# A change to a kernel

A Trainium2 kernel in Tile for eight cores. Each change is traced through the code before it is run; then its result is given, and at the end why.

## The inputs

From the reference program:

~~~python
D_MODEL = 1024
BATCH = 1
SEQ = 1024
DEPTH = 1
D_A = 2 * D_MODEL
CHUNK = 128
G_A = D_A // 128
N_HEADS_B = 8
HEAD_DIM_B = 128
D_B = N_HEADS_B * HEAD_DIM_B
PATTERNS = ((128, 1), (512, 4), (2048, 16))
N_SIDE = 64
BLK = 64
NEG = -1e30
EPS = 1e-6
SPLIT_WIDTHS = (D_A, D_A, D_A, D_B, D_B, D_B, D_B, D_MODEL, D_MODEL)
N_IN = sum(SPLIT_WIDTHS)
SPLIT_OFFS = tuple(int(o) for o in np.cumsum(SPLIT_WIDTHS)[:-1])
kernel_name = "hybrid_gmlp_dilated_attn_encoder"
_first_inputs = setup_float32
_narrow_inputs = setup_float32
_drawn_inputs = setup_float32
def setup_float32(seed: int = 0) -> dict:
    key = jax.random.key(0)
    ks = jax.random.split(key, 14)
    f32 = jnp.float32
    nrm = lambda k, shape, scale: jax.random.normal(k, shape, f32) * scale
    return {
        "x": jax.random.normal(ks[0], (BATCH, SEQ, D_MODEL), f32),
        "w_in": nrm(ks[1], (DEPTH, D_MODEL, N_IN), D_MODEL ** -0.5),
        "b_gate": nrm(ks[2], (DEPTH, 2 * D_MODEL), 0.02),
        "g_pre": 1.0 + nrm(ks[3], (DEPTH, D_MODEL), 0.02),
        "g_post": 1.0 + nrm(ks[4], (DEPTH, D_MODEL), 0.02),
        "sgu_ln_g": 1.0 + nrm(ks[5], (DEPTH, D_A), 0.02),
        "sgu_ln_b": nrm(ks[6], (DEPTH, D_A), 0.02),
        "w_spatial": nrm(ks[7], (DEPTH, G_A, CHUNK, CHUNK), CHUNK ** -0.5),
        "b_spatial": 1.0 + nrm(ks[8], (DEPTH, G_A, CHUNK), 0.1),
        "w_proj_a": nrm(ks[9], (DEPTH, D_A, D_MODEL), D_A ** -0.5),
        "w_proj_b": nrm(ks[10], (DEPTH, D_B, D_MODEL), D_B ** -0.5),
        "w_out": nrm(ks[11], (DEPTH, D_MODEL, D_MODEL), D_MODEL ** -0.5),
    }
def setup_float32(seed=0):
    import zlib
    import numpy as np
    out = dict(_first_inputs(seed))
    spreads = {}
    factors = {}
    for name, (base, spread) in spreads.items():
        noise = np.random.default_rng([zlib.crc32(name.encode()), seed]).standard_normal(out[name].shape)
        drawn = base * np.exp(spread * noise) if base else spread * noise
        out[name] = __import__('jax').numpy.asarray(drawn.astype(out[name].dtype))
    for name, factor in factors.items():
        out[name] = (out[name] * factor).astype(out[name].dtype)
    return out
def setup_float32(seed=0):
    out = dict(_narrow_inputs(seed))
    wider = {'b_gate': 11.25, 'g_post': 4.57, 'sgu_ln_g': 6.56, 'sgu_ln_b': 6.38}
    for name, times in wider.items():
        mean = out[name].mean()
        out[name] = (mean + times * (out[name] - mean)).astype(out[name].dtype)
    return out
def setup_float32(seed=0):
    import zlib
    import numpy as np
    out = dict(_drawn_inputs(seed))
    spreads = {}
    factors = {}
    for name, (base, spread) in spreads.items():
        noise = np.random.default_rng([zlib.crc32(name.encode()), seed]).standard_normal(out[name].shape)
        drawn = base * np.exp(spread * noise) if base else spread * noise
        out[name] = __import__('jax').numpy.asarray(drawn.astype(out[name].dtype))
    for name, factor in factors.items():
        out[name] = (out[name] * factor).astype(out[name].dtype)
    return out
def setup_inputs():
    return {k: jnp.asarray(v).astype(jnp.bfloat16) for k, v in setup_float32(0).items()}
~~~

## The kernel

This version passes the check below.

~~~python
import math
import numpy as np
import concourse.bass as bass
from concourse import mybir
from concourse.kernels.custom_comms.operand import DstId, remote_transfer
from concourse.libnrt import (
    PhysicalAddress,
    get_dma_mask_from_physical,
    logical_to_physical_core_id,
)
from concourse.kernels.custom_comms.mesh import (
    tile_mesh_allgather_device,
    tile_mesh_alltoall_device,
)
BF = mybir.dt.bfloat16
F32 = mybir.dt.float32
AF = mybir.ActivationFunctionType
OP = mybir.AluOpType
GROUPS = [list(range(8))]
D, S, NH = 1024, 1024, 8
DA = 2048
EPS = 1e-6
NTB = 480
TW = 3 * 256 + NTB
ET = mybir.EngineType
def input_shard_spec():
    a8 = ("core_a", "core_b", "hbm")
    return {
        "sgu_ln_g": (None, a8),
        "sgu_ln_b": (None, a8),
        "w_spatial": (None, a8, None, None),
        "b_spatial": (None, a8, None),
    }
def bias_tables():
    row = np.arange(128)
    tq = (4 * (row % 32) + row // 32)[:, None]
    w = np.arange(256)[None, :]
    d = np.abs(w - 64 - tq)
    n = np.abs(np.arange(NTB)[None, :] - 224 - (row % 32)[:, None])
    cnt = (n <= 64).astype(np.float64) + (n % 4 == 0)
    out = np.empty((NH, 128, TW), np.float32)
    for h in range(NH):
        slope = 2.0 ** (-8.0 * (h + 1) / NH)
        for v, ok in enumerate((w >= 64, w >= 0, w < 192)):
            out[h, :, 256 * v:256 * (v + 1)] = np.where((d <= 64) & ok, -slope * d, -1e30)
        out[h, :, 768:] = np.where(cnt > 0, -slope * 4 * n + np.log(np.maximum(cnt, 1)), -1e30)
    return out
def rank0_route(arm):
    rank = arm.logical % 8
    dst = logical_to_physical_core_id(arm.logical - rank, arm.node_id_4, trn_type="TRN2")
    pa = PhysicalAddress.from_phys(dst)
    return rank, pa.rid, pa.pnc, get_dma_mask_from_physical(arm.pa.phys, dst)
def kernel(tc, ins, outs):
    nc = tc.nc
    V, A, P, T, SP = nc.vector, nc.scalar, nc.gpsimd, nc.tensor, nc.sync
    x = ins["x"][0]
    w_in = ins["w_in"][0]
    out = outs[0][0]
    tabs = nc.inline_tensor(bias_tables(), name="attn_bias")
    ident = nc.inline_tensor(np.eye(128, dtype=np.float32), name="ident")
    pid = nc.partition_id()
    with (
        tc.sbuf_pool(name="c", bufs=1) as c,
        tc.sbuf_pool(name="w2", bufs=2) as w2,
        tc.sbuf_pool(name="w3", bufs=3) as w3,
        tc.psum_pool(name="mm", bufs=6) as pm,
        tc.psum_pool(name="ps", bufs=2) as pss,
        tc.manual_schedule(engines={ET.PE, ET.Activation, ET.DVE}),
    ):
        A.preload_act_table_set("natural_log_exp_and_others")
        idf = c.tile([128, 128], F32, name="idf")
        A.dma_start(idf[:], ident[:, :])
        xall = c.tile([128, 8, 1024], BF, name="xall", tag="xall")
        xs = [xall[:, b, :] for b in range(8)]
        wi = w_in.rearrange("(p k) n -> p k n", p=128)
        def wload(name, off, width, **kw):
            t = c.tile([128, 4, 2, width], BF, name=name, **kw)
            SP.dma_start(t[:].rearrange("p j e n -> p (j e) n"), wi[:, :, bass.ds(pid * width + off, width)])
            return t
        def xload(b):
            SP.dma_start(xs[b], x[128 * b:128 * (b + 1), :])
        xload(0)
        g_pre = c.tile([128, 1024], BF, name="g_pre", tag="gpost")
        SP.dma_start(g_pre[:], ins["g_pre"][0:1, :].broadcast_to([128, 1024]))
        xload(1)
        w_va = wload("w_va", DA, 256)
        for b in range(2, 8):
            xload(b)
        w_u = wload("w_u", 0, 256)
        w_qk = c.tile([128, 2, 4, 2, 128], BF, name="w_qk")
        w_vz = c.tile([128, 2, 4, 2, 128], BF, name="w_vz")
        w_q, w_k, w_vb, w_zb = w_qk[:, 0], w_qk[:, 1], w_vz[:, 0], w_vz[:, 1]
        def hload(t, o):
            SP.dma_start(t.rearrange("p j e n -> p (j e) n"), wi[:, :, bass.ds(pid * 128 + 3 * DA + 1024 * o, 128)])
        hload(w_k, 1)
        hload(w_q, 0)
        hload(w_vb, 2)
        bias = c.tile([128, TW], F32, name="bias")
        SP.dma_start(bias[:], tabs[bass.ds(pid, 1), :, :].rearrange("o p x -> (o p) x"))
        w_z = wload("w_z", 2 * DA, 256)
        hload(w_zb, 3)
        ws = c.tile([128, 2, 128], BF, name="ws")
        SP.dma_start(ws[:], ins["w_spatial"][0].rearrange("g p q -> p g q"))
        bs = c.tile([1, 2, 128], BF, name="bs")
        SP.dma_start(bs[:], ins["b_spatial"][0:1, :, :])
        lng = c.tile([128, 256], BF, name="lng")
        SP.dma_start(lng[:], ins["sgu_ln_g"][0:1, :].broadcast_to([128, 256]))
        lnb = c.tile([128, 256], BF, name="lnb")
        SP.dma_start(lnb[:], ins["sgu_ln_b"][0:1, :].broadcast_to([128, 256]))
        bg = c.tile([128, 16], BF, name="bg")
        SP.dma_start(bg[:], ins["b_gate"][0].rearrange("(m p) -> p m", p=128), allow_slow_non_contiguous=True)
        w_gs, wpa, wpbs, wos = [], [], [], []
        def late(lst, name, tag, shape, src):
            t = c.tile(shape, BF, name=name, tag=tag)
            A.dma_start(t[:], src)
            lst.append(t)
        def ld_g(i):
            o = 3 * DA + 4 * 1024 + 512 * i
            late(w_gs, f"w_g{i}", f"w_g{i}", [128, 8, 512], wi[:, :, o:o + 512])
        def ld_pa(i):
            late(wpa, f"wpa{i}", f"wpa{i}", [128, 4, 1024], ins["w_proj_a"][0].rearrange("(k p) n -> p k n", p=128)[:, 4 * i:4 * i + 4, :])
        def ld_pb(i):
            late(wpbs, f"wpb{i}", ["w_va", "w_u", "w_qk", "w_z"][i], [128, 2, 1024],
                 ins["w_proj_b"][0].rearrange("(k p) n -> p k n", p=128)[:, 2 * i:2 * i + 2, :])
        def ld_o(i):
            late(wos, f"wo{i}", f"w_g{i}", [128, 4, 1024], ins["w_out"][0].rearrange("(k p) n -> p k n", p=128)[:, 4 * i:4 * i + 4, :])
        xown = c.tile([128, 1024], BF, name="xown")
        SP.dma_start(xown[:], x[bass.ds(pid * 128, 128), :])
        zero = c.tile([128, 512], BF, name="zero")
        V.memset(zero[:], 0.0)
        epsc = c.tile([128, 1], F32, name="epsc")
        V.memset(epsc[:], EPS)
        lhalf = c.tile([128, 1], F32, name="lhalf")
        V.memset(lhalf[:], math.log(0.5))
        ones = c.tile([1, 128], BF, name="ones")
        V.memset(ones[:], 1.0)
        bgh = c.tile([128, 16], F32, name="bgh")
        P.tensor_scalar(bgh[:], bg[:], 0.5, None, OP.mult)
        idb = c.tile([128, 128], BF, name="idb")
        P.tensor_copy(idb[:], idf[:])
        pw = pm.tile([128, 512], F32, name="mm")
        for i in range(11):
            T.matmul(pw[:], zero[:, 0:128], zero[:], start=True, stop=True)
        xT = c.tile([128, 4, 1024, 2], BF, name="xT")
        xTf = xT[:].rearrange("p j t e -> p j (t e)").bitcast(F32)
        vg = c.tile([128, 8, 256], BF, name="vg")
        vb = c.tile([128, 8, 128], BF, name="vb")
        st = c.tile([128, 8, 2], F32, name="st")
        junk = c.tile([128, 1024], BF, name="junk", tag="ya")
        ss = c.tile([128, 8], F32, name="ss")
        rr = c.tile([128, 8], F32, name="rr")
        def rms(b):
            A.activation(junk[:], xs[b], AF.Square, accum_out=ss[:, b:b + 1])
            A.activation(rr[:, b:b + 1], ss[:, b:b + 1], AF.Ln, bias=epsc[:], scale=1.0 / D)
            A.activation(rr[:, b:b + 1], rr[:, b:b + 1], AF.Exp, scale=-0.5)
        xn, pt = {}, {}
        def gmul(b, eng):
            xn[b] = w3.tile([128, 1024], BF, name="xnp" if eng is P else "xnv")
            eng.tensor_tensor(xn[b][:], xs[b], g_pre[:], OP.mult)
        def xnorm(b):
            V.tensor_scalar(xn[b][:], xn[b][:], rr[:, b:b + 1], None, OP.mult)
        def trans(b):
            pt[b] = pss.tile([128, 4, 128], F32, name="big")
            for j in range(4):
                T.transpose(pt[b][:, j, :], xn[b][:].bitcast(F32).rearrange("t (p j) -> t j p", j=4)[:, j, :], idf[:])
        def evac(b, eng):
            o = xTf[:, :, 128 * b:128 * (b + 1)]
            if eng is V:
                V.tensor_copy(o, pt[b][:])
            else:
                A.copy(o, pt[b][:])
        pvs = {}
        def v_a(b):
            if b % 2 == 0:
                pvs[b // 2] = pm.tile([128, 2, 256], F32, name="mm")
            pv = pvs[b // 2][:, b % 2, :]
            for j in range(4):
                for e in range(2):
                    T.matmul(pv, xT[:, j, 128 * b:128 * (b + 1), e], w_va[:, j, e, :],
                             start=(b % 2 == 0 and j + e == 0), stop=(j + e == 4), skip_group_check=True)
        def v_out(i):
            A.activation(vg[:, 2 * i:2 * i + 2, :], pvs[i][:], AF.Gelu_apprx_tanh)
        def v_stat(b):
            s6 = w2.tile([128, 6], F32, name="s6")
            V.bn_stats(s6[:], vg[:, b, :])
            V.bn_aggr(st[:, b, :], s6[:])
        for b in range(8):
            rms(b)
        for b in (3, 5, 7):
            gmul(b, P)
        gmul(0, V)
        xnorm(0)
        trans(0)
        gmul(1, V)
        evac(0, V)
        xnorm(1)
        v_a(0)
        trans(1)
        gmul(2, V)
        evac(1, V)
        v_a(1)
        xnorm(2)
        for b in range(2, 8):
            trans(b)
            if b < 7:
                xnorm(b + 1)
            evac(b, V)
            if b in (2, 4):
                gmul(b + 2, V)
            if b >= 3:
                v_a(b - 1)
        v_a(7)
        for i in range(4):
            v_out(i)
            v_stat(2 * i)
            v_stat(2 * i + 1)
        m2 = c.tile([128, 8], F32, name="m2")
        V.tensor_tensor(m2[:], st[:, :, 0], st[:, :, 0], OP.mult)
        V.tensor_tensor(st[:, :, 1], st[:, :, 1], m2[:], OP.add)
        sta = c.tile([128, 8, 16], F32, name="sta")
        tile_mesh_allgather_device(
            tc, sta[:], st[:].rearrange("p b s -> p (b s)"), "R p f -> S p R f", replica_groups=GROUPS
        )
        xTo = c.tile([128, 4, 128, 2], BF, name="xTo")
        V.tensor_copy(
            xTo[:].rearrange("p j t e -> p j (t e)"),
            xT[:].rearrange("p j t e -> p j (t e)")[:, :, bass.ds(pid * 256, 256)],
        )
        def proj(w, m, h):
            p = pm.tile([128, 512], F32, name="mm")
            for j in range(4):
                for e in range(2):
                    T.matmul(
                        p[:], w[:, j, e, 128 * m:128 * (m + 1)], xT[:, j, 512 * h:512 * (h + 1), e],
                        start=(j + e == 0), stop=(j == 3 and e == 1),
                    )
            return p
        uz = c.tile([128, 2, 1024], BF, name="uz")
        zb = c.tile([128, 1024], BF, name="zb")
        for m in range(2):
            for h in range(2):
                p = proj(w_u, m, h)
                A.activation(uz[:, m, 512 * h:512 * (h + 1)], p[:], AF.Gelu_apprx_tanh)
                ld_g(2 * m + h)
        sum2 = c.tile([128, 16], F32, name="sum2")
        V.tensor_reduce(sum2[:], sta[:].rearrange("p r f -> p f r"), axis=mybir.AxisListType.X, op=OP.add)
        V.tensor_scalar(sum2[:], sum2[:], 0.125, None, OP.mult)
        mv = sum2[:].rearrange("p (b s) -> p b s", s=2)
        var = c.tile([128, 8], F32, name="var")
        V.tensor_tensor(var[:], mv[:, :, 0], mv[:, :, 0], OP.mult)
        V.tensor_tensor(var[:], mv[:, :, 1], var[:], OP.subtract)
        V.tensor_scalar(var[:], var[:], 0.0, EPS, OP.max, OP.add)
        A.preload_act_table_set("natural_log_exp_and_others")
        rstd = c.tile([128, 8], F32, name="rstd")
        A.activation(rstd[:], var[:], AF.Ln)
        A.activation(rstd[:], rstd[:], AF.Exp, scale=-0.5)
        for b in range(8):
            V.tensor_scalar(vg[:, b, :], vg[:, b, :], mv[:, b, 0:1], rstd[:, b:b + 1], OP.subtract, OP.mult)
        V.tensor_tensor(vg[:], vg[:], lng[:].unsqueeze(1).broadcast_to([128, 8, 256]), OP.mult)
        V.tensor_tensor(vg[:], vg[:], lnb[:].unsqueeze(1).broadcast_to([128, 8, 256]), OP.add)
        wsT = c.tile([128, 2, 128], BF, name="wsT")
        for g in range(2):
            p = pm.tile([128, 128], BF, name="mm")
            T.transpose(p[:], ws[:, g, :], idb[:])
            V.tensor_copy(wsT[:, g, :], p[:])
        qT = c.tile([128, 8, 4, 32], BF, name="qT")
        kT = c.tile([128, 1152], BF, name="kT")
        kc = c.tile([128, 4, 256], BF, name="kc")
        V.memset(kT[:, 0:64], 0.0)
        V.memset(kT[:, 1088:1152], 0.0)
        for h in range(2):
            p = proj(w_k, 0, h)
            A.copy(kT[:, 64 + 512 * h:64 + 512 * (h + 1)], p[:])
            V.tensor_copy(kc[:, :, 128 * h:128 * (h + 1)], p[:].rearrange("e (n r) -> e r n", r=4))
            ld_pa(h)
        for h in range(2):
            p = proj(w_q, 0, h)
            A.mul(qT[:, 4 * h:4 * h + 4, :, :], p[:].rearrange("e (b n r) -> e b r n", b=4, r=4), 128 ** -0.5)
            ld_pa(2 + h)
        A.preload_act_table_set("exp_and_others")
        PT = c.tile([128, 8, 4, 128], BF, name="PT", tag="xall")
        vbc = c.tile([128, 2, 4, 128], BF, name="vbc")
        vd = nc.dram_tensor("vd", [1024, 128], BF)
        mns, prs, ls, pss_ = {}, {}, {}, {}
        def scores(b):
            ps = pss_[b] = pss.tile([128, 512], F32, name="big")
            T.matmul(ps[:, 0:256], qT[:, b, :, :].rearrange("e r n -> e (r n)"), kT[:, 128 * b:128 * b + 256],
                     start=True, stop=True, skip_group_check=True)
            for r in range(4):
                T.matmul(ps[32 * r:32 * (r + 1), 256:512], qT[:, b, r, :], kc[:, r, :],
                         start=True, stop=True, skip_group_check=True, tile_position=(0, 32 * r))
        def smax(b):
            ps = pss_[b]
            sb = w2.tile([128, 512], F32, name="sb")
            mx = w2.tile([128, 2], F32, name="mx")
            v = 256 * (0 if b == 0 else 2 if b == 7 else 1)
            o = 768 + 224 - 32 * b
            V.tensor_tensor_reduce(sb[:, 0:256], ps[:, 0:256], bias[:, v:v + 256], -1.0, 3e38, OP.add, OP.min, mx[:, 0:1])
            V.tensor_tensor_reduce(sb[:, 256:512], ps[:, 256:512], bias[:, o:o + 256], -1.0, mx[:, 0:1], OP.add, OP.min, mx[:, 1:2])
            pr = prs[b] = w2.tile([128, 512], BF, name="pr")
            ls[b] = w2.tile([128, 1], F32, name="l")
            A.activation(pr[:], sb[:], AF.Exp, bias=mx[:, 1:2], scale=-1.0, accum_out=ls[b][:])
        dgs = {}
        def snorm(b):
            rl = w2.tile([128, 1], F32, name="rl")
            V.reciprocal(rl[:], ls[b][:])
            dgs[b] = w2.tile([128, 128], BF, name="dg")
            V.tensor_scalar(dgs[b][:], idb[:], rl[:], None, OP.mult)
        def ptrans(b):
            pt = pm.tile([128, 4, 128], F32, name="mm")
            for i in range(4):
                T.matmul(pt[:, i, :], prs[b][:, 128 * i:128 * (i + 1)], dgs[b][:], start=True, stop=True, skip_group_check=True)
            A.copy(PT[:, b, :, :], pt[:])
        def vb_half(h):
            p = pm.tile([128, 4, 128], F32, name="mm")
            for q in range(4):
                i = 4 * h + q
                for j in range(4):
                    for e in range(2):
                        kw = dict(start=(q + j + e == 0), stop=(j == 3 and e == 1), skip_group_check=True)
                        if i < 7:
                            T.matmul(p[:, q, :], xT[:, j, 64 + 128 * i:192 + 128 * i, e], w_vb[:, j, e, :], **kw)
                        else:
                            T.matmul(p[0:64, q, :], xT[:, j, 960:1024, e], w_vb[:, j, e, :], tile_position=(0, 0), **kw)
                            T.matmul(p[64:128, q, :], xT[:, j, 0:64, e], w_vb[:, j, e, :], tile_position=(0, 64), **kw)
            V.tensor_copy(vb[:, 4 * h:4 * h + 4, :], p[:])
        def z_step(m, h):
            hs = slice(512 * h, 512 * (h + 1))
            p = proj(w_z, m, h)
            th = w2.tile([128, 512], BF, name="th")
            A.activation(th[:], p[:], AF.Tanh, scale=0.5)
            def rest():
                zs = w2.tile([128, 512], BF, name="zs")
                V.scalar_tensor_tensor(zs[:], th[:], 1.0, p[:], OP.add, OP.mult)
                V.tensor_tensor(uz[:, m, hs], uz[:, m, hs], zs[:], OP.mult)
            return rest
        def zb_step(h):
            p = proj(w_zb, 0, h)
            th = w2.tile([128, 512], BF, name="th")
            A.activation(th[:], p[:], AF.Tanh, scale=0.5)
            return lambda: V.scalar_tensor_tensor(zb[:, 512 * h:512 * (h + 1)], th[:], 1.0, p[:], OP.add, OP.mult)
        gate = c.tile([128, 16, 128], BF, name="gate")
        def g_step(m4):
            p = pm.tile([128, 4, 128], F32, name="mm")
            for mm in range(4):
                for j in range(4):
                    for e in range(2):
                        T.matmul(p[:, mm, :], w_gs[m4][:, 2 * j + e, 128 * mm:128 * (mm + 1)], xTo[:, j, :, e],
                                 start=(j + e == 0), stop=(j == 3 and e == 1))
            for mm in range(4):
                m = 4 * m4 + mm
                A.activation(gate[:, m, :], p[:, mm, :], AF.Tanh, bias=bgh[:, m:m + 1], scale=0.5)
        ya = c.tile([128, 8, 2, 128], BF, name="ya")
        yaT = c.tile([128, 8, 2, 128], BF, name="yaT")
        def sgu():
            for g in range(2):
                for h in range(2):
                    p = pm.tile([128, 512], F32, name="mm")
                    T.matmul(p[:].rearrange("p (r t) -> p r t", r=4), ones[:], bs[:, g, :].unsqueeze(1).broadcast_to([1, 4, 128]), start=True, stop=False, skip_group_check=True)
                    for q in range(4):
                        b = 4 * h + q
                        T.matmul(p[:, 128 * q:128 * (q + 1)], vg[:, b, 128 * g:128 * (g + 1)], wsT[:, g, :],
                                 start=False, stop=(q == 3), skip_group_check=True)
                    V.scalar_tensor_tensor(
                        ya[:, 4 * h:4 * h + 4, g, :], p[:].rearrange("p (b t) -> p b t", b=4), 0.5,
                        uz[:, g, 512 * h:512 * (h + 1)].rearrange("p (b t) -> p b t", b=4), OP.mult, OP.mult,
                    )
            tile_mesh_alltoall_device(
                tc, yaT[:].rearrange("p r i t -> p r (i t)"), ya[:].rearrange("p r i t -> p r (i t)"), replica_groups=GROUPS
            )
        fill = [lambda: z_step(0, 0), lambda: z_step(0, 1), lambda: z_step(1, 0), lambda: z_step(1, 1),
                lambda: zb_step(0), lambda: zb_step(1), lambda: g_step(0), lambda: g_step(1)]
        vb_half(0)
        scores(0)
        scores(1)
        smax(0)
        vb_half(1)
        SP.dma_start(vd[64:960, :].rearrange("(i p) e -> p i e", p=128), vb[:, 0:7, :])
        SP.dma_start(vd[960:1024, :], vb[0:64, 7, :])
        SP.dma_start(vd[0:64, :], vb[64:128, 7, :])
        for i in range(2):
            SP.dma_start(vbc[:, i, :, :], vd[512 * i:512 * (i + 1), :].rearrange("(p r) e -> p r e", r=4))
        rest = None
        for b in range(8):
            snorm(b)
            if b < 7:
                smax(b + 1)
            if rest:
                rest()
            rest = fill[b]()
            ptrans(b)
            if b < 6:
                scores(b + 2)
            if b < 3:
                ld_pb(b)
            if b == 5:
                sgu()
        ld_pb(3)
        gpost = c.tile([128, 1024], BF, name="gpost")
        A.dma_start(gpost[:], ins["g_post"][0:1, :].broadcast_to([128, 1024]))
        g_step(2)
        yb = c.tile([128, 1024], BF, name="yb")
        for h in range(2):
            p = pm.tile([128, 4, 4, 32], F32, name="mm")
            for q in range(4):
                b = 4 * h + q
                for i in range(2):
                    T.matmul(p[:, q, :, :].rearrange("e r n -> e (r n)"), vb[:, (b - 1 + i) % 8, :], PT[:, b, i, :],
                             start=(q + i == 0), stop=False, skip_group_check=True)
            for r in range(4):
                for i in range(2):
                    T.matmul(p[:, :, r, :], vbc[:, i, r, :], PT[:, 4 * h:4 * h + 4, 2 + i, 32 * r:32 * (r + 1)],
                             start=False, stop=(r + i == 4), skip_group_check=True)
            for q in range(4):
                b = 4 * h + q
                tok = lambda t: t[:, 128 * b:128 * (b + 1)].rearrange("e (n r) -> e r n", r=4)
                V.scalar_tensor_tensor(tok(yb), p[:, q, :, :], 0.5, tok(zb), OP.mult, OP.mult)
        ybT = c.tile([128, 8, 128], BF, name="ybT")
        tile_mesh_alltoall_device(
            tc, ybT[:], yb[:].rearrange("p (r t) -> p r t", r=8), replica_groups=GROUPS
        )
        g_step(3)
        ld_o(0)
        ld_o(1)
        A.preload_act_table_set("natural_log_exp_and_others")
        mT = c.tile([128, 8, 128], BF, name="mT")
        ta = c.tile([128, 8, 128], F32, name="ta", tag="f4")
        for h in range(2):
            q = slice(4 * h, 4 * h + 4)
            psA = pm.tile([128, 4, 128], F32, name="mm")
            for m in range(4):
                o = 128 * (4 * h + m)
                for k in range(16):
                    T.matmul(psA[:, m, :], wpa[k // 4][:, k % 4, o:o + 128], yaT[:, k // 2, k % 2, :], start=(k == 0), stop=(k == 15))
            V.scalar_tensor_tensor(ta[:, q, :], gate[:, q, :], 1.0, psA[:], OP.add, OP.mult)
        for h in range(2):
            q = slice(4 * h, 4 * h + 4)
            psB = pm.tile([128, 4, 128], F32, name="mm")
            for m in range(4):
                o = 128 * (4 * h + m)
                for k in range(8):
                    T.matmul(psB[:, m, :], wpbs[k // 2][:, k % 2, o:o + 128], ybT[:, k, :], start=(k == 0), stop=(k == 7))
            tb = w2.tile([128, 4, 128], F32, name="tb", tag="sb")
            V.scalar_tensor_tensor(tb[:], gate[:, 8 + 4 * h:12 + 4 * h, :], 1.0, psB[:], OP.add, OP.mult)
            V.tensor_tensor(mT[:, q, :], ta[:, q, :], tb[:], OP.add)
        po = [pss.tile([128, 512], F32, name="big") for h in range(2)]
        junk3 = c.tile([128, 1024], BF, name="junk3", tag="ya")
        s2 = c.tile([128, 2], F32, name="s2")
        yg = c.tile([128, 1024], F32, name="yg", tag="f4")
        for kk in range(2):
            for h in range(2):
                for k in range(4 * kk, 4 * kk + 4):
                    T.matmul(po[h][:], mT[:, k, :], wos[k // 4][:, k % 4, 512 * h:512 * (h + 1)], start=(k == 0), stop=(k == 7))
        for h in range(2):
            hs = slice(512 * h, 512 * (h + 1))
            A.activation(junk3[:, hs], po[h][:], AF.Square, accum_out=s2[:, h:h + 1])
            V.tensor_tensor(yg[:, hs], po[h][:], gpost[:, hs], OP.mult)
        sq = c.tile([128, 1], F32, name="sq")
        V.tensor_tensor(sq[:], s2[:, 0:1], s2[:, 1:2], OP.add)
        A.activation(sq[:], sq[:], AF.Ln, bias=epsc[:], scale=0.25 / D)
        A.activation(sq[:], sq[:], AF.Exp, bias=lhalf[:], scale=-0.5)
        fin = c.tile([128, 1024], BF, name="fin")
        allo = c.tile([128, 8, 1024], BF, name="allo", tag="xall")
        for h in range(2):
            hs = slice(512 * h, 512 * (h + 1))
            V.scalar_tensor_tensor(fin[:, hs], yg[:, hs], sq[:], xown[:, hs], OP.mult, OP.add)
        with tc.collective(replica_groups=GROUPS, shared_outs=[allo[:]], sems=2) as cc:
            for arm in tc.SwitchCoreId([ET.Pool], n=256):
                rank, rid, pnc, mask = rank0_route(arm)
                if rank == 0:
                    cc.wait_entry_barrier(synchronizes=[allo[:]])
                    total = sum(
                        bin(get_dma_mask_from_physical(
                            logical_to_physical_core_id(arm.logical + r, arm.node_id_4, trn_type="TRN2"), arm.pa.phys
                        )).count("1")
                        for r in range(1, 8)
                    )
                    for h in range(2):
                        cc.wait_inc(cc.sems[h], total, acquire=[allo[:, 1:, 512 * h:512 * (h + 1)]])
                else:
                    for h in range(2):
                        hs = slice(512 * h, 512 * (h + 1))
                        cc.remote_dma_fused([
                            remote_transfer(
                                dst_ids=[DstId(rid=rid, pnc=pnc)], dma_engine_mask=mask, remote_sem=cc.sems[h].sem,
                                src=fin[:, hs], dst=allo[:, rank, hs],
                            )
                        ])
        SP.dma_start(out[0:128, :], fin[:])
        with tc.If(pid == 0):
            for h in range(2):
                hs = slice(512 * h, 512 * (h + 1))
                SP.dma_start(out.rearrange("(r p) f -> p r f", p=128)[:, 1:, hs], allo[:, 1:, hs])
~~~

## The check

Each version is built for the chip and then run in the instruction-level simulator with its race detector on. The run must end, and the outputs must be finite and agree with the reference within bounds. A version can fail by a data race, a semaphore race, a deadlock, NaN or inf, wrong values, a read of memory that it has not written, or a refusal by the build. The simulator fills memory that was never written with NaN and refuses most reads of bytes that still belong to an earlier tile. Tile gives a tile its slot at its first write; tiles of one tag take their slots in the order in which the code first writes them, while other ready work may be reordered; a deadlock over slots is found when the kernel is built.

## Change 1, to the kernel above

~~~diff
--- before.py
+++ after.py
@@ -57,6 +57,7 @@
     w_in = ins["w_in"][0]
     out = outs[0][0]
     tabs = nc.inline_tensor(bias_tables(), name="attn_bias")
+    pairs = nc.inline_tensor(np.tile(np.eye(64, dtype=np.float32), (2, 2)), name="pairs")
     ident = nc.inline_tensor(np.eye(128, dtype=np.float32), name="ident")
     pid = nc.partition_id()
     with (
@@ -65,7 +66,7 @@
         tc.sbuf_pool(name="w3", bufs=3) as w3,
         tc.psum_pool(name="mm", bufs=6) as pm,
         tc.psum_pool(name="ps", bufs=2) as pss,
-        tc.manual_schedule(engines={ET.PE, ET.Activation, ET.DVE}),
+        tc.manual_schedule(engines={ET.PE, ET.Activation, ET.DVE, ET.SP}),
     ):
         A.preload_act_table_set("natural_log_exp_and_others")
         idf = c.tile([128, 128], F32, name="idf")
@@ -80,7 +81,7 @@
         def xload(b):
             SP.dma_start(xs[b], x[128 * b:128 * (b + 1), :])
         xload(0)
-        g_pre = c.tile([128, 1024], BF, name="g_pre", tag="gpost")
+        g_pre = c.tile([128, 1024], BF, name="g_pre")
         SP.dma_start(g_pre[:], ins["g_pre"][0:1, :].broadcast_to([128, 1024]))
         xload(1)
         w_va = wload("w_va", DA, 256)
@@ -124,8 +125,12 @@
                  ins["w_proj_b"][0].rearrange("(k p) n -> p k n", p=128)[:, 2 * i:2 * i + 2, :])
         def ld_o(i):
             late(wos, f"wo{i}", f"w_g{i}", [128, 4, 1024], ins["w_out"][0].rearrange("(k p) n -> p k n", p=128)[:, 4 * i:4 * i + 4, :])
-        xown = c.tile([128, 1024], BF, name="xown")
-        SP.dma_start(xown[:], x[bass.ds(pid * 128, 128), :])
+        xown = c.tile([128, 2, 512], BF, name="xown")
+        xo = x[bass.ds(pid * 128, 128), :].rearrange("(c p) f -> p c f", c=2)
+        for h in range(2):
+            SP.dma_start(xown[64 * h:64 * (h + 1), :, :], xo[:, :, 512 * h:512 * (h + 1)])
+        pm2 = c.tile([128, 128], F32, name="pm2")
+        SP.dma_start(pm2[:], pairs[:, :])
         zero = c.tile([128, 512], BF, name="zero")
         V.memset(zero[:], 0.0)
         epsc = c.tile([128, 1], F32, name="epsc")
@@ -396,8 +401,11 @@
             if b == 5:
                 sgu()
         ld_pb(3)
-        gpost = c.tile([128, 1024], BF, name="gpost")
-        A.dma_start(gpost[:], ins["g_post"][0:1, :].broadcast_to([128, 1024]))
+        gpost = c.tile([128, 512], BF, name="gpost2")
+        for h in range(2):
+            A.dma_start(gpost[64 * h:64 * (h + 1), :], ins["g_post"][0:1, 512 * h:512 * (h + 1)].broadcast_to([64, 512]))
+        ld_o(0)
+        ld_o(1)
         g_step(2)
         yb = c.tile([128, 1024], BF, name="yb")
         for h in range(2):
@@ -419,51 +427,61 @@
         tile_mesh_alltoall_device(
             tc, ybT[:], yb[:].rearrange("p (r t) -> p r t", r=8), replica_groups=GROUPS
         )
+        mT = c.tile([128, 8, 128], BF, name="mT")
+        ta = c.tile([128, 2, 8, 64], F32, name="ta", tag="f4")
+        fin = c.tile([128, 2, 512], BF, name="fin")
+        yg = c.tile([128, 2, 512], F32, name="yg")
+        junk3 = c.tile([128, 512], BF, name="junk3", tag="ya")
+        s2 = c.tile([128, 2], F32, name="s2")
+        sq = c.tile([128, 2], F32, name="sq")
+        po = {}
+        def pa(ch, mid=None):
+            ts = slice(64 * ch, 64 * (ch + 1))
+            psA = pm.tile([128, 8, 64], F32, name="mm")
+            for m in range(8):
+                if m == 4 and mid:
+                    mid()
+                for k in range(16):
+                    T.matmul(psA[:, m, :], wpa[k // 4][:, k % 4, 128 * m:128 * (m + 1)], yaT[:, k // 2, k % 2, ts],
+                             start=(k == 0), stop=(k == 15))
+            V.scalar_tensor_tensor(ta[:, ch, :, :], gate[:, 0:8, ts], 1.0, psA[:], OP.add, OP.mult)
+        def pb(ch):
+            ts = slice(64 * ch, 64 * (ch + 1))
+            for h in range(2):
+                psB = pm.tile([128, 4, 64], F32, name="mm")
+                q = slice(4 * h, 4 * h + 4)
+                for m in range(4):
+                    o = 128 * (4 * h + m)
+                    for k in range(8):
+                        T.matmul(psB[:, m, :], wpbs[k // 2][:, k % 2, o:o + 128], ybT[:, k, ts], start=(k == 0), stop=(k == 7))
+                tb = w2.tile([128, 4, 64], F32, name="tb")
+                V.scalar_tensor_tensor(tb[:], gate[:, 8 + 4 * h:12 + 4 * h, ts], 1.0, psB[:], OP.add, OP.mult)
+                V.tensor_tensor(mT[:, q, ts], ta[:, ch, q, :], tb[:], OP.add)
+        def wo(ch):
+            po[ch] = pss.tile([128, 512], F32, name="big")
+            for k in range(8):
+                for h in range(2):
+                    T.matmul(po[ch][64 * h:64 * (h + 1), :], mT[:, k, 64 * ch:64 * (ch + 1)],
+                             wos[k // 4][:, k % 4, 512 * h:512 * (h + 1)], start=(k == 0), stop=(k == 7),
+                             tile_position=(0, 64 * h), skip_group_check=True)
+            A.activation(junk3[:], po[ch][:], AF.Square, accum_out=s2[:, ch:ch + 1])
+            V.tensor_tensor(yg[:, ch, :], po[ch][:], gpost[:], OP.mult)
+        def norm(ch):
+            pq = pm.tile([128, 1], F32, name="mm")
+            T.matmul(pq[:], pm2[:], s2[:, ch:ch + 1], start=True, stop=True)
+            A.activation(sq[:, ch:ch + 1], pq[:], AF.Ln, bias=epsc[:], scale=0.25 / D)
+            A.activation(sq[:, ch:ch + 1], sq[:, ch:ch + 1], AF.Exp, bias=lhalf[:], scale=-0.5)
+            V.scalar_tensor_tensor(fin[:, ch, :], yg[:, ch, :], sq[:, ch:ch + 1], xown[:, ch, :], OP.mult, OP.add)
+        pa(0)
         g_step(3)
-        ld_o(0)
-        ld_o(1)
         A.preload_act_table_set("natural_log_exp_and_others")
-        mT = c.tile([128, 8, 128], BF, name="mT")
-        ta = c.tile([128, 8, 128], F32, name="ta", tag="f4")
-        for h in range(2):
-            q = slice(4 * h, 4 * h + 4)
-            psA = pm.tile([128, 4, 128], F32, name="mm")
-            for m in range(4):
-                o = 128 * (4 * h + m)
-                for k in range(16):
-                    T.matmul(psA[:, m, :], wpa[k // 4][:, k % 4, o:o + 128], yaT[:, k // 2, k % 2, :], start=(k == 0), stop=(k == 15))
-            V.scalar_tensor_tensor(ta[:, q, :], gate[:, q, :], 1.0, psA[:], OP.add, OP.mult)
-        for h in range(2):
-            q = slice(4 * h, 4 * h + 4)
-            psB = pm.tile([128, 4, 128], F32, name="mm")
-            for m in range(4):
-                o = 128 * (4 * h + m)
-                for k in range(8):
-                    T.matmul(psB[:, m, :], wpbs[k // 2][:, k % 2, o:o + 128], ybT[:, k, :], start=(k == 0), stop=(k == 7))
-            tb = w2.tile([128, 4, 128], F32, name="tb", tag="sb")
-            V.scalar_tensor_tensor(tb[:], gate[:, 8 + 4 * h:12 + 4 * h, :], 1.0, psB[:], OP.add, OP.mult)
-            V.tensor_tensor(mT[:, q, :], ta[:, q, :], tb[:], OP.add)
-        po = [pss.tile([128, 512], F32, name="big") for h in range(2)]
-        junk3 = c.tile([128, 1024], BF, name="junk3", tag="ya")
-        s2 = c.tile([128, 2], F32, name="s2")
-        yg = c.tile([128, 1024], F32, name="yg", tag="f4")
-        for kk in range(2):
-            for h in range(2):
-                for k in range(4 * kk, 4 * kk + 4):
-                    T.matmul(po[h][:], mT[:, k, :], wos[k // 4][:, k % 4, 512 * h:512 * (h + 1)], start=(k == 0), stop=(k == 7))
-        for h in range(2):
-            hs = slice(512 * h, 512 * (h + 1))
-            A.activation(junk3[:, hs], po[h][:], AF.Square, accum_out=s2[:, h:h + 1])
-            V.tensor_tensor(yg[:, hs], po[h][:], gpost[:, hs], OP.mult)
-        sq = c.tile([128, 1], F32, name="sq")
-        V.tensor_tensor(sq[:], s2[:, 0:1], s2[:, 1:2], OP.add)
-        A.activation(sq[:], sq[:], AF.Ln, bias=epsc[:], scale=0.25 / D)
-        A.activation(sq[:], sq[:], AF.Exp, bias=lhalf[:], scale=-0.5)
-        fin = c.tile([128, 1024], BF, name="fin")
-        allo = c.tile([128, 8, 1024], BF, name="allo", tag="xall")
-        for h in range(2):
-            hs = slice(512 * h, 512 * (h + 1))
-            V.scalar_tensor_tensor(fin[:, hs], yg[:, hs], sq[:], xown[:, hs], OP.mult, OP.add)
+        pb(0)
+        pa(1, lambda: wo(0))
+        norm(0)
+        pb(1)
+        wo(1)
+        norm(1)
+        allo = c.tile([128, 2, 8, 512], BF, name="allo", tag="xall")
         with tc.collective(replica_groups=GROUPS, shared_outs=[allo[:]], sems=2) as cc:
             for arm in tc.SwitchCoreId([ET.Pool], n=256):
                 rank, rid, pnc, mask = rank0_route(arm)
@@ -475,19 +493,21 @@
                         )).count("1")
                         for r in range(1, 8)
                     )
-                    for h in range(2):
-                        cc.wait_inc(cc.sems[h], total, acquire=[allo[:, 1:, 512 * h:512 * (h + 1)]])
+                    for ch in range(2):
+                        cc.wait_inc(cc.sems[ch], total, acquire=[allo[:, ch, 1:, :]])
                 else:
-                    for h in range(2):
-                        hs = slice(512 * h, 512 * (h + 1))
+                    for ch in range(2):
                         cc.remote_dma_fused([
                             remote_transfer(
-                                dst_ids=[DstId(rid=rid, pnc=pnc)], dma_engine_mask=mask, remote_sem=cc.sems[h].sem,
-                                src=fin[:, hs], dst=allo[:, rank, hs],
+                                dst_ids=[DstId(rid=rid, pnc=pnc)], dma_engine_mask=mask, remote_sem=cc.sems[ch].sem,
+                                src=fin[:, ch, :], dst=allo[:, ch, rank, :],
                             )
                         ])
-        SP.dma_start(out[0:128, :], fin[:])
+        oview = out.rearrange("(r c p) f -> c p r f", c=2, p=64)
+        for ch in range(2):
+            for h in range(2):
+                SP.dma_start(oview[ch, :, 0, 512 * h:512 * (h + 1)], fin[64 * h:64 * (h + 1), ch, :])
         with tc.If(pid == 0):
-            for h in range(2):
-                hs = slice(512 * h, 512 * (h + 1))
-                SP.dma_start(out.rearrange("(r p) f -> p r f", p=128)[:, 1:, hs], allo[:, 1:, hs])
+            for ch in range(2):
+                for h in range(2):
+                    SP.dma_start(oview[ch, :, 1:, 512 * h:512 * (h + 1)], allo[64 * h:64 * (h + 1), ch, 1:, :])
~~~

### Trace

1. The diff, hunk by hunk.
 - `pairs`: new inline DRAM tensor, `np.tile(np.eye(64), (2, 2))`, 128x128 fp32.
 - `manual_schedule` gains `ET.SP`.
 - `g_pre` loses tag `gpost`.
 - `xown` becomes [128, 2, 512], loaded by two DMAs; new `pm2` (fp32, 512 B).
 - `gpost` becomes [128, 512] named `gpost2`; `ld_o(0)`, `ld_o(1)` move ahead of `g_step(2)` (slots `w_g0`, `w_g1`).
 - The tail is rewritten as `pa`, `pb`, `wo`, `norm` over two 64-token chunks. `yg` leaves tag `f4`, `tb` leaves tag `sb`, and `pq` takes an `mm` bank.
 - `allo` becomes [128, 2, 8, 512]; the two semaphores now count chunks.
 - The output goes through `oview`.

2. SP order. Can in-order SP block itself? Its stream is the input loads (each into a slot not used before), `xown`, `pm2`, the `vd` stores, the `vbc` loads, then the output stores. The `vd` stores wait on both `vb_half` copies, written above them; `vbc` reads `vd` after those stores. Each explicit SP instruction depends only on earlier code, so no backward wait arises. What the mesh helpers issue on SP is not printed.

3. Layout of `xown`. `xo` has p in 0..63, c in 0..1, token 64c+p. Half h writes partitions 64h..64h+63 with features 512h..512h+511, so `xown[64h+p, c, f]` is x(64c+p, 512h+f). Both halves are written. `gpost[64h+p, f]` is g_post(512h+f), also in two 64-row DMAs. These agree with the `po` layout if `po[ch][64h+t, f]` is token 64ch+t, feature 512h+f; step 7 tests that.

4. Moved weight loads. Does `ld_o(0)` overwrite weights still needed? `fill[6]` and `fill[7]` are `g_step(0)` and `g_step(1)`, the only readers of `w_g0` and `w_g1`, and both are traced before the moved lines. `g_step(2)` and `g_step(3)` use `w_g2` and `w_g3`. On the Activation queue these DMAs wait for earlier PE matmuls, which wait for nothing behind them. Closed by `fill[b]()` running through b=7.

5. SBUF bytes per partition, small tiles rounded to 32.
 - `idf` 512, `xall` 16384, `g_pre` 2048, five w tiles (`w_va`, `w_u`, `w_qk`, `w_vz`, `w_z`) 20480, `bias` 4992: 44416.
 - `ws`, `bs`, `lng`, `lnb` 2048 and `bg` 32: 46496.
 - `w_g0..3` 32768, `wpa0..3` 32768: 112032.
 - `xown` 2048, `pm2` 512, `zero` 1024, `epsc`/`lhalf` 64, `ones` 256, `bgh` 64, `idb` 256: 116256.
 - `xT` 16384, `vg` 4096, `vb` 2048, `st` 64, tag `ya` 4096, `ss`/`rr` 64, `m2` 32, `sta` 512, `xTo` 2048: 145600.
 - `uz` 4096, `zb` 2048, `sum2`/`var`/`rstd` 128, `wsT` 512, `qT` 2048, `kT` 2304, `kc` 2048, `vbc` 2048, `gate` 4096, `yaT` 4096: 169024.
 - `gpost2` 1024, `yb`, `ybT`, `mT` 6144, `ta` 4096, `yg` 4096, `fin` 2048, `s2`/`sq` 64: 186496.
 - `w2`: 2 x (`sb` 2048, `pr` 1024, `th` 1024, `zs` 1024, `tb` 1024, `dg` 256, four small 128) = 13056: 199552.
 - `w3`: `xnp` and `xnv`, 3 x 2048 each = 12288: 211840.

 The Trainium skill's SBUF page gives about 208 KiB usable. The printed tiles fit with about 1,000 bytes to spare. Any staging allocated inside the mesh helpers is not printed, so this stays a residual risk.

6. `pa`. `psA` is 8 x 64 fp32, exactly one 2 KiB bank. Groups run one m at a time, k=0 start to k=15 stop. Does the start at m=1 spoil m=0? It clears bits, not data, and m=0 receives no more additions. In `pa(1)`, `wo(0)` runs at m=4, between finished group 3 and unstarted group 4, in the other PSUM pool. The `ta` write is [128, 8, 64] on both sides; `gate[:, 0:8]` comes from `g_step(0)` and `g_step(1)`, both earlier.

7. `wo`. For k=0, h=0 starts on partitions 0..63, then h=1 starts on 64..127 of the same bank; k=1, h=0 must still accumulate. Does the second start clear the first half's bits? The Trainium skill's PSUM page puts the zero region at the bank times the written quadrants: quadrants 0-1 against 2-3, hence independent. K=128 and M=64 with tile positions (0,0) and (0,64) match the output start partitions. These are different column tiles of one row tile, so the row-tile collision does not apply. M indexes `mT[:, k, 64ch:64ch+64]`, so row 64h+t is token 64ch+t, with features 512h onward. The layout assumed in step 3 holds.

8. `pb`. `psB` uses 4 x 64 fp32 = 1 KiB, for o = 0..384 and then 512..896. The slices `gate[:, 8:12, ts]` or `[:, 12:16, ts]`, `ta[:, ch, q, :]` and `mT[:, q, ts]` are all [128, 4, 64]. Gate rows 8..15 come from `g_step(2)` and `g_step(3)`, both ahead of `pb(0)`. `pb(1)` writes other columns of `mT` than `wo(0)` reads.

9. `norm`. out[j] = sum over i of pm2[i,j]*s2[i]. With `pairs` this is s2[j%64] + s2[j%64+64], the sum over all 1024 features, present on both halves. Both operands are fp32 in SBUF and the output is [128,1] fp32 in PSUM; fp32 matmul loads its own weights. Scale `0.25 / D` and bias `lhalf` keep the old arithmetic. `s2[:, ch]` is written by `accum_out` in `wo(ch)` before `norm(ch)`. Column 1 is not read early, since `norm(0)` takes 0:1.

10. Slots and waits. At most a few `mm` tiles are alive in the tail: `psA` of chunk 1, then `pq`, then `psB`, against six slots. `po[0]` and `po[1]` follow the finished scores in the two `big` slots. `junk3` follows `ya` in tag `ya`, waiting for the alltoall's reads; PE already needs that exchange for `yaT` in `pa(0)`. DVE order: `pb(0)`, yg of chunk 0, `ta` of chunk 1, fin of chunk 0, `pb(1)`, yg and fin of chunk 1. Every producer is traced ahead of its consumer, so no cycle forms among these data waits. Activation and DVE both read `po[ch]`; Tile serializes same-bank pairs.

11. Activation tables. `preload_act_table_set` still comes after `g_step(3)`'s Tanh; only Square, Ln and Exp follow, and `rms` already used those three under that set name.

12. Gather. Each sender moves 128 x 512 per semaphore, two sends, as before. Do bytes match counts? `cc.sems[ch]` acquires `allo[:, ch, 1:, :]` and the senders write `allo[:, ch, rank, :]` with that same semaphore. `total` is a mask bit count, untouched. `fin[:, ch, :]` is written by `norm(ch)` before the collective. `allo` keeps its entry barrier, and `PT` was last read by the yb matmuls.

13. Output. `oview[ch, p, r, f]` is row 128r+64ch+p. Slot r=0 takes [64, 512] from `fin[64h:64h+64, ch, :]`; rank 0 then takes [64, 7, 512] from `allo[64h:64h+64, ch, 1:, :]`. Four DMAs each cover both halves and both chunks; rows and columns are disjoint and complete.

14. Weighing. No fault followed from the printed lines. The riskiest new access is the interleaved pair of accumulation groups in one `po` bank, closed by `po[ch][64 * h:64 * (h + 1), :]` keeping them in separate quadrants. Behind it stand the SBUF margin of about 1,000 bytes and unseen helper allocation. The forecast is a pass.

Verdict before the run: it passes the check (chance of passing: 79 in 100).

### Result

The version passed the check.

## Why change 1 passed

A near version read memory that it had not written, or went out of bounds:

~~~text
concourse.bass_interp.WorkerFailure: Worker process crashed during simulation: 1 (exit code 1), 2 (exit code 1), 3 (exit code 1), 4 (exit code 1), 5 (exit code 1), 6 (exit code 1), 7 (exit code 1), 8 (exit code 1)
Worker 1 raised RuntimeError: Attempt to read data for sbuf tensor gate_533 (id: 73) accessed memory that's uninitialized
(The other workers' errors are in this exception's `raised`, and on stderr.)
~~~

From that version to this one:

~~~diff
--- before.py
+++ after.py
@@ -436,8 +436,10 @@
         sq = c.tile([128, 2], F32, name="sq")
         po = {}
-        def pa(ch):
+        def pa(ch, mid=None):
             ts = slice(64 * ch, 64 * (ch + 1))
             psA = pm.tile([128, 8, 64], F32, name="mm")
             for m in range(8):
+                if m == 4 and mid:
+                    mid()
                 for k in range(16):
                     T.matmul(psA[:, m, :], wpa[k // 4][:, k % 4, 128 * m:128 * (m + 1)], yaT[:, k // 2, k % 2, ts],
@@ -472,9 +474,8 @@
             V.scalar_tensor_tensor(fin[:, ch, :], yg[:, ch, :], sq[:, ch:ch + 1], xown[:, ch, :], OP.mult, OP.add)
         pa(0)
-        pb(0)
         g_step(3)
         A.preload_act_table_set("natural_log_exp_and_others")
-        wo(0)
-        pa(1)
+        pb(0)
+        pa(1, lambda: wo(0))
         norm(0)
         pb(1)
~~~

The easiest place to break was the order in which `gate` is filled and read. `pb(ch)` reads `gate[:, 8 + 4 * h:12 + 4 * h, ts]`; at h=1 that is rows 12..15, which only `g_step(3)` writes (`m = 4 * m4 + mm` gives 12..15). The line that keeps it right is `g_step(3)` standing ahead of `pb(0)`.

The near version called `pb(0)` directly after `pa(0)`, before `g_step(3)`. Its `scalar_tensor_tensor` for h=1 therefore read rows that no instruction had yet been traced to write, so no dependency could make it wait. The message names exactly that tile: `gate_533` "accessed memory that's uninitialized". Two rules meet here: in the simulator this never-written memory may not be read, and in Tile a dependency is found only on accesses already traced. `pa(0)` may stay ahead of `g_step(3)`, since it reads `gate[:, 0:8, ts]`, filled by `g_step(0)` and `g_step(1)`.

The interleaved groups in `po[ch]` also hold: the two halves lie in quadrants 0-1 and 2-3, and the Trainium skill's PSUM page confines a start's clearing to the written quadrants of the bank. In `pa(1)`, `wo(0)` follows `pb(0)`, which has filled its columns of `mT`.

On a chip. No chip run of this version is shown, and a pass in the simulator leaves that open.

The trace in hindsight. The forecast was right. Step 8 decided it: "Gate rows 8..15 come from `g_step(2)` and `g_step(3)`, both ahead of `pb(0)`", the very order the near version lacked. Step 14 ranked the `po` groups as riskiest, sound but not where the near version failed. The recounted listing in step 5 gives 211840 and a margin of about 1,000 bytes; the pass settles that the build found space, including whatever the helpers allocate. Step 2's doubt about helper instructions on SP, which rested on left-out lines, is settled as far as the run completing.

To carry over. When a tail is split into chunks and its calls are reordered, list for each call the exact rows of every shared tile it reads and check that the call writing those rows is written earlier.
